# A change to a kernel

A Trainium2 kernel in Tile. Each change is traced through the code before it is run; then its result is given, and at the end why.

## The inputs

From the reference program:

~~~python
D_MODEL = 1024
BATCH = 1
SEQ = 512
DEPTH = 2
HEAD_DIM = 64
ROPE_DIM = HEAD_DIM // 4
ROPE_THETA = 500000.0
NORM_EPS = 1e-6
Q_BLOCK = 128
D_FF = 4 * D_MODEL
A_HEADS = 8
A_NOPE = HEAD_DIM - ROPE_DIM
A_KV_RANK = 256
IDX_HEADS = 8
IDX_DIM = 64
TOPK_MAX = 256
B_HEADS = 8
C_HEADS = 16
C_KV_GROUPS = 2
C_HPG = C_HEADS // C_KV_GROUPS
CMP_LEN = 32
CMP_STRIDE = 16
CMP_HIDDEN = 2 * HEAD_DIM
SEL_LEN = 64
SEL_N_MAX = 16
WINDOW = 512
N_BRANCH = 3
FORCE_SCORE = 1e4
AB_WIDTHS = (A_HEADS * HEAD_DIM, A_KV_RANK, ROPE_DIM, IDX_HEADS * IDX_DIM, IDX_DIM, IDX_HEADS,
             B_HEADS * HEAD_DIM, B_HEADS * HEAD_DIM, B_HEADS * HEAD_DIM, B_HEADS)
AB_IN = sum(AB_WIDTHS)
C_WIDTHS = (C_HEADS * HEAD_DIM,) + (C_KV_GROUPS * HEAD_DIM,) * 6 + (C_HEADS * N_BRANCH,)
C_IN = sum(C_WIDTHS)
MIX_WIDTH_AB = (A_HEADS + B_HEADS) * HEAD_DIM
MIX_WIDTH_C = C_HEADS * HEAD_DIM
N_EVEN = (DEPTH + 1) // 2
N_ODD = DEPTH // 2
DEPTH_2 = 1
CHUNK = 64
DA_HEADS = 4
DA_HEAD_DIM = 64
def setup_inputs(seed=0):
    out = dict(first_inputs(seed))
    for name, value in second_inputs(seed + 1).items():
        if name != "x":
            out[name + "_2"] = value
    return out
def setup_inputs(seed=0):
    import zlib
    import numpy as np
    out = dict(_drawn_inputs(seed))
    spreads = {}
    factors = {'a_kv_norm': 5.487,
     'a_kidx_norm': 2.954,
     'c_pe_k': 25.96,
     'c_pe_v': 5.017,
     'qn_g_2': 8.0,
     'kn_g_2': 5.425,
     'lam_q1_2': 5.761,
     'lam_k1_2': 5.164,
     'lam_q2_2': 10.753,
     'lam_k2_2': 2.804,
     'subln_g_2': 15.058,
     'sb_out_g_2': 13.511,
     'b_router_g_2': 21.704,
     'b_router_e_2': 23.264,
     'g_ffn_2': 5.74}
    for name, (base, spread) in spreads.items():
        noise = np.random.default_rng([zlib.crc32(name.encode()), seed]).standard_normal(out[name].shape)
        drawn = base * np.exp(spread * noise) if base else spread * noise
        out[name] = __import__('jax').numpy.asarray(drawn.astype(out[name].dtype))
    for name, factor in factors.items():
        out[name] = (out[name] * factor).astype(out[name].dtype)
    return out
~~~

## The kernel

This version passes the check below. Parts that the changes do not touch are left out, as marked.

~~~python
import math
from contextlib import ExitStack
import numpy as np
import concourse.bass as bass
import concourse.tile as tile
from concourse import mybir
from concourse._compat import with_exitstack
F32 = mybir.dt.float32
F32R = mybir.dt.float32r
I32 = mybir.dt.int32
AF = mybir.ActivationFunctionType
ALU = mybir.AluOpType
AX = mybir.AxisListType
PSUM = bass.MemoryType.PSUM
DRAM = bass.MemoryType.DRAM
S = 512
D = 1024
NT = 4
KD = 8
# ... lines 20 to 22 left out
SM0 = [('pv', 6), ('T', 4), ('max', 1), ('hi', 5), ('norm', 3), ('qk', 0), ('lo', 5), ('out', 7), ('exp', 2)]
SM1 = [('hi', 5), ('norm', 3), ('T', 4), ('max', 1), ('qk', 0), ('exp', 2), ('lo', 5), ('pv', 6), ('out', 8)]
CM = [('min', 2), ('sm', 3), ('qk', 1), ('out', 6), ('T', 5), ('sc', 0)]
DA = [('qk1', 0), ('hi', 6), ('pv', 7), ('max1', 1), ('T', 5), ('join', 4), ('scale', 3), ('lo', 6), ('exp1', 1)]
# ... lines 27 to 36 left out
VEC = {'attn0': (0, 3, 10, 12, 22, 27, 31), 'attn1': (1, 2, 4, 5, 6, 13, 20, 22, 26, 32, 33, 34, 36), 'attn2': (7, 10, 17, 20, 22, 25)}
BIG = 1e30
SCALE = 0.125
NE, CAP = 32, 64
# ... lines 41 to 53 left out
DB = 8
SW = 3
SLAGS = [('a', 5), ('ah', 5), ('sl', 3), ('pv', 7), ('cum', 4), ('qk', 0), ('min', 1), ('log', 1), ('max', 2), ('sh', 2), ('al', 6)]
SPV = 6
SRMS = (1, 3, 4, 5, 5, 7, 8)
DRMS = (0, 3, 4, 5, 6, 8, 8)
DSTAG = 6
SS = 5
SL = 6
SA = 2
DTAIL = 13
STAIL = 10
# ... lines 66 to 71 stand in the diff
def tile_kernel(ctx: ExitStack, tc: tile.TileContext, I, out, stage=None, start=None):
    nc = tc.nc
    pool = lambda name, bufs=1, **kw: ctx.enter_context(tc.tile_pool(name=name, bufs=bufs, **kw))
    phase = lambda name: tc.tile_pool(name=name, bufs=1, reuse_waits="tile")
    const = pool("const")
    big = pool("big")
    wpool = pool("wts")
    psum = pool("psum", 8, space=PSUM)
    small = pool("small", 2)
    dram = pool("dram", space=DRAM)
    ctx.enter_context(tc.manual_schedule())
    def ps(rows=128, cols=512):
        t = psum.tile([128, 512], F32, tag="ps", name="ps")
        return t[:rows, :cols]
# ... lines 86 to 90 left out
    load_x = lambda t: nc.sync.dma_start(x[:, t], I["x"][t * 128:(t + 1) * 128])
    for t in range(1 if start is None else NT):
        load_x(t)
    nc.gpsimd.dma_start(cst, I["const"][:, 0:640])
    def late_constants():
        nc.gpsimd.dma_start(rows, I["rows"].to_broadcast([128, NROWS]))
        nc.gpsimd.dma_start(cols, I["cols"])
        nc.gpsimd.dma_start(rtab.rearrange("p a t d -> p (a t d)"), I["const"][:, K_COS:K_COS + 128])
    nc.scalar.preload_act_table_set("natural_log_exp_and_others")
    ident = cst[:, K_ID:K_ID + 128]
# ... lines 101 to 123 stand in the diff
    order = ["attn0", "mlp0", "attn1", "mlp1", "fin", "attn2", "moe"]
    active = lambda name: start is None or order.index(name) > order.index(start)
    if active("attn0"):
        plan_start("attn0")
        plan_dense(I["wsm"], 0, KD, 0, 352)
        for c0 in (784, 1368, 1880, 2392, 0):
            plan_dense(w_ab, 0, KD, c0, 512)
        plan_dense(I["uk"], 0, 2, 0, 512)
        plan_dense(I["uv"], 0, 2, 0, 512)
        for c in range(2):
            plan_dense(I["ab_w_out"], 4, 4, c * 512, 512)
            plan_dense(I["ab_w_out"], 0, 4, c * 512, 512)
# ... lines 136 to 138 left out
    if active("attn1"):
        plan_start("attn1")
        for c0, n in ((1024, 512), (1536, 304), (0, 512), (512, 512)):
            plan_dense(w_c, 0, KD, c0, n)
        for c in range(2):
            plan_dense(I["c_w_out"], 0, KD, c * 512, 512)
        plan_end(2)
    if active("mlp1"):
        plan_mlp(I["mlp_w1"][1], I["mlp_w2"][1])
    if active("attn2"):
        plan_start("attn2")
        for c in range(6):
            plan_dense(I["w_in_2"], 0, KD, c * 512, 512)
        for c in range(2):
            plan_dense(I["w_o_2"], 0, KD, c * 512, 512)
        plan_end(2)
    raws, units = [], []
    pool_lo = [0]
# ... lines 157 to 191 stand in the diff
        i = taken[0]
# ... lines 193 to 198 stand in the diff
            nc.vector.tensor_tensor(lo, src, hi, ALU.subtract)
        else:
            nc.scalar.activation(hi, src, AF.Copy, scale=scale)
            nc.vector.scalar_tensor_tensor(lo, src, scale, hi, ALU.mult, ALU.subtract)
    def mm3(dst, ah, al, bh, bl, start, stop, **kw):
        nc.tensor.matmul(dst, ah, bh, start=start, stop=False, **kw)
        nc.tensor.matmul(dst, ah, bl, start=False, stop=False, **kw)
        nc.tensor.matmul(dst, al, bh, start=False, stop=stop, **kw)
    def rstd(ss, n, width):
        m = small.tile([128, 8], F32, tag="rs_m", name="rs_m", bufs=1)[:, :n]
# ... lines 209 to 218 left out
    def hand_over(pt, use):
        for t, p in enumerate(pt):
            if t == len(pt) // 2:
                weights(taken[0], nsplit)
            use(t, p)
    def tok_mm(p, t, u, nk, ah, al, unit):
        tt = slice(t * 128, (t + 1) * 128)
        passes = [(a[u + k], unit[0], k) for k in range(2) for a in (ah, al)] + [(ah[u + k], unit[1], k) for k in range(2)]
        for n, (a, w, k) in enumerate(passes):
            nc.tensor.matmul(p, a[:, tt], w[:, k], start=u == 0 and n == 0, stop=u == nk - 2 and n == 5)
    def chunks(a, nk):
        return a if isinstance(a, list) else [a[:, k] for k in range(nk)]
    def dense_tok(n, nk, ah, al, use, filler=None, fine=None, begun=None, before=None, ending=None, last=0):
        ah, al = chunks(ah, nk), chunks(al, nk)
        pt = begun or [ps(128, n) for _ in range(NT)]
        for u in range(4 if begun else 0, nk - 2 * last, 2):
            unit = next_unit()
            for t in range(NT):
                tok_mm(pt[t], t, u, nk, ah, al, unit)
                if fine:
                    fine()
            if u == nk - 2:
                hand_over(pt, use)
            if filler:
                filler()
        if last:
            got = [next_unit(1) for _ in range(last)]
            before()
            for t in range(NT):
                for u in range(last):
                    tok_mm(pt[t], t, nk - 2 * (last - u), nk, ah, al, got[u])
                use(t, pt[t])
                if t == 0:
                    weights(taken[0], nsplit)
                ending(t)
    def begin_tok(n, nk, ah, al, turn):
        ah, al = chunks(ah, nk), chunks(al, nk)
        pt = [ps(128, n) for _ in range(NT)]
        two = [next_unit(2), next_unit(1)]
        for t in range(NT):
            for u in range(2):
                tok_mm(pt[t], t, 2 * u, nk, ah, al, two[u])
# ... lines 261 to 263 left out
    def after(n, *jobs):
        left = [None] * n + list(jobs)
        def step():
            job = left.pop(0) if left else None
            if job:
                job()
        return step
    def T_mm(p, f, u, nk, bh, bl, unit, tt, start, **kw):
        ff = slice(f * 128, (f + 1) * 128)
        passes = [(unit[0], b, k) for k in range(2) for b in (bh, bl)] + [(unit[1], bh, k) for k in range(2)]
        for n, (w, b, k) in enumerate(passes):
            nc.tensor.matmul(p[:, tt], w[:, k, ff], b[:, u + k, tt], start=start and n == 0, stop=u == nk - 2 and n == 5, **kw)
    def dense_T(n, nk, bh, bl, use, filler=None, fine=None, begun=None):
        nf = n // 128
        pt = begun or [ps() for _ in range(nf)]
        for u in range(4 if begun else 0, nk, 2):
            unit = next_unit()
            for f in range(nf):
                T_mm(pt[f], f, u, nk, bh, bl, unit, slice(0, S), u == 0, skip_group_check=begun is not None)
                if fine:
                    fine()
            if u == nk - 2:
                hand_over(pt, use)
            if filler:
                filler()
    def begin_T(n, nk, bh, bl, turn):
        nf = n // 128
        pt = [ps() for _ in range(nf)]
        two = [next_unit(2), next_unit(1)]
        for t0, w in ((0, 1), (1, 1), (2, 2)):
            tt = slice(t0 * 128, (t0 + w) * 128)
            for u in range(2):
                for f in range(nf):
                    T_mm(pt[f], f, 2 * u, nk, bh, bl, two[u], tt, t0 == 0 and u == 0, skip_group_check=True)
# ... lines 298 to 300 left out
    class Norm:
        def __init__(self, grow, th, tl, room, grow2=None, roots=None, first=False):
            self.roots = roots
            self.th, self.tl, rows_ = th, tl, (grow,) if grow2 is None else (grow, grow2)
            self.ss = small.tile([128, 3 * NT], F32, tag="ss8", name="ss8", bufs=1)
            self.gains, xr = room[:len(rows_)], room[len(rows_):]
            self.xr = [xr[t % len(xr)] for t in range(NT)]
            for a, g in zip(self.gains, rows_):
                (nc.sync if first else nc.gpsimd).dma_start(a, I["gains"][g:g + 1].to_broadcast([128, D]))
                if first:
                    nc.vector.tensor_scalar(a, a, -0.5, None, op0=ALU.mult)
                else:
                    nc.scalar.activation(a, a, AF.Copy, scale=-0.5)
        def square(self, t, c, fresh=False):
            cc = slice(c * 512, c * 512 + 512)
            k = slice(2 * t + c, 2 * t + c + 1)
            nc.scalar.activation(self.xr[t if c or fresh else 0][:, cc], x[:, t, cc], AF.Square, accum_out=self.ss[:, k])
            if c == 0:
                nc.vector.tensor_scalar(self.ss[:, k], self.ss[:, k], 1.0 / D, EPS, op0=ALU.mult, op1=ALU.add)
        def times(self, dst, t, gain, ss, rest, amid=lambda: None):
# ... lines 321 to 327 left out
            amid()
            nc.vector.scalar_tensor_tensor(dst, x[:, t], n, gain, ALU.mult, ALU.mult)
        def scale(self, t, amid=lambda: None, late=lambda: None):
# ... lines 331 to 339 left out
        def turn(self, t):
            xr = self.xr[t]
            tt = slice(t * 128, (t + 1) * 128)
# ... lines 343 to 347 left out
    def rooms(tag, n, bufs):
        return [att.tile([128, D], F32, tag=tag, name="room", bufs=bufs) for _ in range(n)]
    def u_tiles():
        return [big.tile([128, KD, S], F32R, tag="T" + c, name="uT" + c) for c in "hl"]
# ... lines 352 to 355 left out
        norm = Norm(grow, *u_tiles(), rooms("t4", 4, T4), first=True)
# ... lines 357 to 366 left out
    def blocks_T(toks, c0, n=128):
# ... lines 368 to 372 left out
        return tuple(att.tile([128, S], F32R, tag=tag + s, name=tag + s, bufs=bufs) for s in "hl")
# ... lines 374 to 384 left out
    def rope_tok(lst):
        def use(t, p):
            q = att.tile([128, 512], F32, tag="qtok", name="qtok", bufs=4)
            nc.scalar.activation(heads_of(q)[:, :, 16:64], heads_of(p)[:, :, 16:64], AF.Copy)
            rope(heads_of(q), heads_of(p), t, 8)
            lst.append(q)
        return use
    class Pipeline:
        def __init__(self, items, hooks=None):
            self.items, self.hooks, self.at = items, hooks or {}, 0
            self.depth = max(lag for it in items for lag, _ in it) + 1
            self.n = len(items) + self.depth - 1
        def step(self):
            if self.at == self.n:
                return
            step, items = self.at, self.items
            self.at += 1
# ... lines 402 to 404 left out
            for j in range(max(0, step - self.depth + 1), min(step, len(items) - 1) + 1):
                for o, (lag, emit) in enumerate(items[j]):
                    if j + lag == step:
                        todo.append((o, emit))
            for _, emit in sorted(todo, key=lambda e: e[0]):
                emit()
        def run(self, leave=0):
            while self.at < self.n - leave:
                self.step()
    PARTS = (((0, 3),), ((0, 2), (0, 0)), ((0, 1), (1, 1)), ((1, 3),), ((1, 2), (1, 0)))
    def softmax_items(sched, parts, qk, in1, v, out, gate=None):
        items = []
        for n, part in enumerate(parts):
            later = {h for p in parts[n + 1:] for h, _ in p}
            items.append(softmax_item(sched, part, qk, in1, v, out, {h for h, _ in part} - later, gate))
        return items
    def softmax_item(sched, segs, qk, in1, v, out, ended, gate):
        st = {}
        n = len(segs)
        at, w = [], 0
        for _, i in segs:
            at.append(slice(w, w + (i + 1) * 128))
            w += (i + 1) * 128
        def s_qk():
            st["s"] = ps(128, w)
            qk(st["s"], [(h, i, a) for (h, i), a in zip(segs, at)])
        def s_max():
            st["nm"] = att.tile([128, 2], F32, tag="nm", name="nm", bufs=4)
            st["p"] = att.tile([128, S], F32, tag="P", name="P", bufs=PB)
            for c, ((h, i), a) in enumerate(zip(segs, at)):
                nc.vector.tensor_tensor_reduce(st["p"][:, a], st["s"][:, a], in1(h, i), 1.0, 3e38, ALU.add, ALU.min,
                                               st["nm"][:, c:c + 1])
        def s_exp():
            st["sm"] = att.tile([128, 2], F32, tag="sm", name="sm", bufs=4)
            for c, a in enumerate(at):
# ... lines 440 to 442 left out
        def s_norm():
            sm = st["sm"]
            nc.vector.reciprocal(sm[:, :n], sm[:, :n])
            for c, ((h, i), a) in enumerate(zip(segs, at)):
                p = st["p"][:, a]
                nc.gpsimd.tensor_scalar(p, p, sm[:, c:c + 1], 1.0 if gate is None else gate(h, i), op0=ALU.mult, op1=ALU.mult)
# ... lines 449 to 452 left out
        def s_hi():
            st["h"] = att.tile([128, S], F32R, tag="PTh", name="PTh", bufs=3)
            st["l"] = att.tile([128, S], F32R, tag="PTl", name="PTl", bufs=3)
            nc.scalar.activation(st["h"][:, :w], st["t"], AF.Copy)
        def s_lo():
            nc.vector.tensor_tensor(st["l"][:, :w], st["t"], st["h"][:, :w], ALU.subtract)
        def s_pv():
            for (h, i), a in zip(segs, at):
                o, empty, use = out(h)
                pv([(h, i)], [a], o(), v, st["h"], st["l"], empty, use is not None)
        def s_out():
            for h in sorted(ended):
                o, _, use = out(h)
                if use:
                    use(o())
        fs = dict(pv=s_pv, T=s_T, qk=s_qk, hi=s_hi, max=s_max, exp=s_exp, norm=s_norm, lo=s_lo, out=s_out)
        return [(lag, fs[n]) for n, lag in sched]
    def pv(segs, at, o, v, ph, pl, first=True, done=True):
        for (h, i), a in zip(segs, at):
            for j in range(i + 1):
                jj = slice(a.start + j * 128, a.start + (j + 1) * 128)
                vh, vl = v(h, j)
                mm3(o[:, i * 128:(i + 1) * 128], vh, vl, ph[:, jj], pl[:, jj],
                    first and j == 0, done and j == i, skip_group_check=True)
    def qk_pairs(q, k, extra=None):
        def qk(s, segs):
            for h, i, a in segs:
                w = (i + 1) * 128
                ii = slice(i * 128, w)
                (qh, ql), (kh, kl) = q(h), k(h)
                mm3(s[:, a], qh[:, ii], ql[:, ii], kh[:, h % 2, :w], kl[:, h % 2, :w], True, extra is None)
# ... lines 484 to 486 left out
    def evac_diag(kt, p):
        for c in range(2):
            cs = slice(c * 64, c * 64 + 64)
            split_evac(kt[0][cs, c], kt[1][cs, c], p[cs])
    def lazy(f):
        box = []
        def get():
            if not box:
                box.append(f())
            return box[0]
        return get
    def add_to_x(c):
        def add(t, p):
            xs = x[:, t, c * 512:(c + 1) * 512]
            nc.vector.tensor_tensor(xs, p, xs, ALU.add)
        return add
    def last_product(ah, al, room, tiles, last):
        if not upcoming:
            dense_tok(512, KD, ah, al, add_to_x(1))
            return
        grow, grow2, begin, n = upcoming[0]
        norm = Norm(grow, *tiles, room(), grow2)
        def ending(t):
            norm.square(t, 1)
            norm.scale(t, lambda: norm.turn(t - 2) if t >= 2 else None)
        def before():
            pool_lo[0] = 1
            for t in range(NT):
                norm.square(t, 0)
        dense_tok(512, KD, ah, al, add_to_x(1), before=before, ending=ending, last=last)
        pt = begin(n, KD, norm.th, norm.tl, norm.turn)
        seam.append((norm.th, norm.tl, pt))
# ... lines 519 to 543 stand in the diff
        else:
            nc.sync.dma_start(out[t * 128:(t + 1) * 128], x[:, t])
    def hslice(h):
        return slice(h % 2 * 64, h % 2 * 64 + 64)
    def layer_0():
        uh, ul, begun = entry(G_ATTN, begin_tok, 352)
        pool_lo[0] = 1
        ekr = att.tile([128, 128], F32R, name="ekr")
        rT = att.tile([128, S], F32R, name="rT")
        etmp = att.tile([128, 128], F32, name="etmp")
        lemat = att.tile([128, 128], F32, name="lemat")
# ... lines 555 to 557 left out
        nc.scalar.activation(ekr, etmp, AF.Copy)
        nc.scalar.activation(rT, cmask, AF.Copy, scale=0.0)
        nc.vector.memset(ones, 1.0)
        kd = []
        for f in range(4):
            kd.append(tuple(att.tile([128, 2, S], F32R, name=f"kd{f}{c}") for c in range(2)))
# ... lines 564 to 570 left out
        def use_small(t, p):
# ... lines 572 to 578 left out
            nc.scalar.activation(s[:, 0:256], p[:, 0:256], AF.Copy, scale=r[:, 0:1])
# ... lines 580 to 589 left out
            smt.append(s)
        dense_tok(352, KD, uh, ul, use_small, begun=begun)
        def small_T():
            for c in range(2):
                split_evac(ckT[0][:, c], ckT[1][:, c], blocks_T(smt, c * 128), cols[:, C_KV + c:C_KV + c + 1])
            evac_diag(kd[0], blocks_T(smt, 256))
            split_evac(rT[0:16], rT[32:48], blocks_T(smt, 384, 16))
# ... lines 597 to 599 left out
        def decay_rows():
# ... lines 601 to 605 left out
            nc.vector.scalar_tensor_tensor(lf, fz, 0.0, la, ALU.min, ALU.subtract)
# ... lines 607 to 615 left out
            nc.scalar.activation(cq, cmask, AF.Copy, scale=0.0, bias=1.0)
# ... lines 617 to 622 left out
            split_evac(ch, cl, p)
            split_evac(nh, nl, p, -1.0)
# ... lines 625 to 630 left out
        dense_tok(512, KD, uh, ul, rope_tok(qtok), after(1, small_T, decay_rows))
        qi = []
        def turn_qi():
            qi.append(pair_tiles("q", 4))
            split_evac(*qi[-1], blocks_T(qtok, (len(qi) - 1) * 128))
        score = [None] + [att.tile([128, (i + 1) * 128], F32, name=f"score{i}") for i in (1, 2, 3)]
        def idx_item(i, h):
# ... lines 638 to 643 left out
            def s_relu():
                st["r"] = att.tile([128, S], F32, tag="P", name="relu", bufs=PB)
                nc.scalar.activation(st["r"][:, :w], st["s"], AF.Relu)
            def s_acc():
                r, sc, wt = st["r"][:, :w], score[i], wi[:, i, h:h + 1]
                if h == 0:
                    nc.vector.scalar_tensor_tensor(sc, r, wt, cmask[:, 512 - w:], ALU.mult, ALU.subtract)
# ... lines 651 to 663 left out
        def some_topk(n=1):
            for _ in range(n):
                next(steps, None)
        def spread_topk(n):
            return after(0, *[lambda k=k: some_topk((k + 1) * n // 16 - k * n // 16) for k in range(16)])
        def some_scores():
            for _ in range(3):
                scoring.step()
        q_b = []
        def pair_out(lst, tag, scale, bufs):
            def use(f, p):
                lst.append(pair_tiles(tag, bufs))
                split_evac(*lst[-1], p, scale)
            return use
        def v_half():
            return tuple(att.tile([128, NT, 256], F32R, tag="t4", name="v" + s, bufs=T4) for s in "hl")
# ... lines 680 to 686 left out
        dense_tok(512, KD, uh, ul, v_b, fine=spread_topk(TK0[1]))
# ... lines 688 to 702 left out
        items = []
        parts = [[(h + a, i) for a, i in part] for h in range(0, 8, 2) for part in PARTS]
# ... lines 705 to 708 left out
        def prep_pair(f):
            def emit():
# ... lines 711 to 715 left out
                ff = slice(f * 128, (f + 1) * 128)
# ... lines 717 to 721 left out
        def prep_v(a):
            def emit():
# ... lines 724 to 726 left out
                for t in range(NT):
                    p = ps(128, 256)
                    tt = slice(t * 128, (t + 1) * 128)
# ... lines 730 to 750 left out
    def layer_1():
        pool_lo[0] = 1
        uh, ul, begun = entry(G_ATTN + 1, begin_tok, 512)
        cw = []
        for n in ("c_cmp_k_w1", "c_cmp_v_w1"):
            cw.append(att.tile([128, 16, 128], F32, tag="c8", name="cw", bufs=2))
# ... lines 757 to 767 left out
        kst = [[tuple(att.tile([128, S], F32R, name=f"kst{r}{g}{c}") for c in "hl") for g in range(2)] for r in range(2)]
# ... lines 769 to 779 left out
        def twice_T(toks, c):
            p = ps()
            for t in range(NT):
                src = toks[t][:, c].rearrange("p a d -> p (a d)")
# ... lines 784 to 794 left out
            c = att.tile([128, 4, 2, 64], F32, tag="t4", name="ctok", bufs=T4)
# ... lines 796 to 809 left out
        def q_half(c, filler=None, fine=None):
# ... lines 811 to 819 left out
                k = att.tile([128, 8, 2, 64], F32R, tag="t4", name="stk", bufs=T4)
# ... lines 821 to 837 left out
        def windows(kv):
            for ab in range(2):
                xw[kv, ab] = att.tile([128, 2, 32, 8], F32, tag="P", name="xw", bufs=PB)
            for g in range(2):
                p = twice_T(ctok, kv * 2 + g)
                for ab in range(2):
                    for half in range(2):
                        hs = slice(half * 64, half * 64 + 64)
                        src = p[hs].rearrange("p (n m two) -> p n m two", m=8, two=2)[:, :, :, half]
                        add = pe[hs, kv, ab * 8:ab * 8 + 8][:, None, :].to_broadcast([64, 32, 8])
                        nc.vector.tensor_tensor(xw[kv, ab][hs, g], src, add, ALU.add)
        dense_tok(512, KD, uh, ul, use_kv1, begun=begun)
# ... lines 850 to 884 left out
        def compressed():
            p = ps(128, 64)
            nc.tensor.matmul(p, kw2.rearrange("p a d -> p (a d)"), hid[0].rearrange("p g n -> p (g n)"), start=True, stop=True)
            for g in range(2):
                kcs.append([att.tile([128, 256], F32R, tag="kt" + c, name="kcs" + c, bufs=4) for c in "hl"])
# ... lines 890 to 910 left out
        def cmp_item(g, i0):
# ... lines 912 to 942 left out
            def s_out():
                dst = [a[:, 2 * g:2 * g + 2, i0 * 128:(i0 + 2) * 128].rearrange("p a (i n) -> p i a n", i=2) for a in pcT]
                split_evac(dst[0], dst[1], st["t"].rearrange("p (i a n) -> p i a n", i=2, a=2))
            first = [lambda: scores_T(g, 0), lambda: scores_T(g, 1)] if i0 == 0 else []
# ... lines 947 to 950 left out
        def started(h):
            o = ps(64)
            r = slice(h % 4 * 32, h % 4 * 32 + 32)
            mm3(o, vcs[0][r, h // 8], vcs[1][r, h // 8], pcT[0][r, h // 4], pcT[1][r, h // 4], True, False,
                skip_group_check=True, tile_position=(h % 4 * 32, 0))
# ... lines 956 to 968 left out
        items = [cmp_item(0, 0), cmp_item(0, 2)]
# ... lines 970 to 984 left out
    def final_norm():
        gb = att.tile([128, D], F32, name="gfin")
        nc.gpsimd.dma_start(gb, I["gains"][G_FIN:G_FIN + 1].to_broadcast([128, D]))
        for t in range(NT):
            sq = att.tile([128, D], F32, tag="fsq", name="fsq", bufs=2)
# ... lines 990 to 993 left out
    def layer_2():
# ... lines 995 to 1002 left out
        uh, ul, begun = entry(G_A2, begin_tok, 512)
        hot = att.tile([32, 640], F32, tag="t4", name="hot", bufs=T4)
        kd = []
        for f in range(4):
            kd.append(tuple(att.tile([128, 2, S], F32R, name=f"kd{f}{c}") for c in range(2)))
# ... lines 1008 to 1012 left out
        fr = att.tile([4, 640], F32, tag="t4", name="fr", bufs=T4)
        jm = sub.tile([128, 128], F32, name="jm")
        trow = att.tile([128, 384], F32, tag="t4", name="trow", bufs=T4)
# ... lines 1016 to 1049 left out
        def bias_read():
            for h in range(4):
                hankel.append(sub.tile([128, S], F32, tag="P", name="hankel", bufs=DB))
# ... lines 1053 to 1063 left out
        def normed(lst):
            def use(t, p):
                q = sub.tile([128, 512], F32, tag="P", name="qtok", bufs=DB)
                ss = att.tile([128, 8], F32, tag="ss8", name="ss8", bufs=2)
                nc.scalar.activation(q, p, AF.Square)
                nc.vector.tensor_reduce(ss, heads_of(q), AX.X, ALU.add)
                r = rstd(ss, 8, 64)
                nc.vector.tensor_tensor(heads_of(q), heads_of(p), r[:, :, None].to_broadcast([128, 8, 64]), ALU.mult)
                lst.append(q)
# ... lines 1073 to 1083 left out
            return tuple(att.tile([128, NT, 256], F32R, tag="t4", name="v" + s, bufs=T4) for s in "hl")
        def v_both(v):
            def use(t, p):
                if not v:
                    v.extend([v_half(), v_half()])
                for a in range(2):
                    split_evac(v[a][0][:, t], v[a][1][:, t], p[:, a * 256:(a + 1) * 256])
            return use
        vd, vs = [], []
        def columns(segs):
            at, w = [], 0
# ... lines 1095 to 1104 left out
                nc.gpsimd.tensor_tensor(st["sq"], st["o"], st["o"], ALU.mult)
# ... lines 1106 to 1115 left out
                nc.gpsimd.tensor_tensor(st["sq"], st["sq"], st["r"], ALU.mult)
# ... lines 1117 to 1121 left out
                nc.vector.scalar_tensor_tensor(st["sq"], st["o"], gcol, st["r"], ALU.mult, ALU.mult)
# ... lines 1123 to 1134 left out
        def da_part(segs, o, ended):
            st = {"p": {}}
            at, w = columns(segs)
# ... lines 1138 to 1197 left out
        dense_tok(512, KD, uh, ul, normed(dq), after(0, parameters, bias_rows), begun=begun)
        dense_tok(512, KD, uh, ul, normed(dk), fine=after(KF2[0], turn_q, turn_q, turn_q, turn_q, bias_read, *[None] * KF2[1], bias_tiles))
# ... lines 1200 to 1210 left out
        dense_T(512, KD, uh, ul, evac_q, fine=after(SF2[0], *[da.step] * 15))
# ... lines 1212 to 1214 left out
        def sb_items(h0):
            o, z, sp = [lazy(lambda: ps(64)), lazy(lambda: ps(64))], {}, {}
            parts = ((0, 1), (0, 3)), ((0, 2), (1, 2)), ((1, 1), (1, 3)), ((0, 0),), ((1, 0),)
            return [sb_item([(h0 + a, j) for a, j in part], o, z, sp, n == len(parts) - 1)
                    for n, part in enumerate(parts)]
        def sb_item(segs, o, z, sp, last):
            st = {}
            at, w = [], 0
# ... lines 1223 to 1245 left out
            def s_sl():
                lo = sub.tile([128, S], F32R, tag="sl", name="sl", bufs=SL)
# ... lines 1248 to 1250 left out
            def s_cum():
                for (h, j) in segs:
                    for c in range(2):
                        nc.tensor.matmul(z[h, j], ntri, sp[h, j][c], start=False, stop=True, skip_group_check=True)
                        for m in range(j + 1, NT):
                            nc.tensor.matmul(z[h, j][:, (m - j) * 128:], nones, sp[h, m][c], start=False, stop=True,
                                             skip_group_check=True)
# ... lines 1258 to 1266 left out
            def s_pv():
                for n, ((h, j), a) in enumerate(zip(segs, at)):
                    vh, vl = (v[:, j, h % 4 * 64:h % 4 * 64 + 64] for v in vs[h // 4])
                    mm3(o[h % 2]()[:, j * 128:], vh, vl, st["ah"][:, a], st["al"][:, a], j == (1 if h % 2 == 0 else 2), j == 0,
                        skip_group_check=True)
# ... lines 1272 to 1286 left out
        dense_tok(512, KD, uh, ul, v_both(vs), fine=after(SF2[1], *[sb.step] * SF2[2]))
        spare.append(big.tile([128, KD, S], F32, tag="Tl", name="spare"))
# ... lines 1289 to 1291 left out
        dense_tok(512, KD, oh, ol, add_to_x(0), fine=step)
# ... lines 1293 to 1311 left out
    def router(sub, product):
# ... lines 1313 to 1328 left out
        hh = big.tile([128, KD, S], F32R, tag="Th", name="h2h")
        hl = big.tile([128, KD, S], F32R, tag="Tl", name="h2l")
        htok.extend(a.rearrange("p (t c) n -> p t (c n)", t=NT) for a in (hh, hl))
        nc.vector.scalar_tensor_tensor(wr, wr, -0.5, gcol[:, :, None].to_broadcast([128, KD, 36]), ALU.mult, ALU.mult)
        def turn(t):
            for k in range(0, KD, 4):
# ... lines 1335 to 1337 left out
                dst = xT[:, k:k + 4, t * 128:(t + 1) * 128]
                src = p.rearrange("p (k n) -> p k n", k=4)
# ... lines 1340 to 1403 left out
        for s in range(NT):
            nc.tensor.matmul(p[:, (s + 1) * NE:].rearrange("p (t n) -> p t n", n=NE), ones,
                             m[:, s][:, None, :].to_broadcast([128, NT - s, NE]), start=False, stop=s == NT - 1,
                             skip_group_check=True)
# ... lines 1408 to 1419 left out
    def experts(sub, posT, ghl):
# ... lines 1421 to 1423 left out
        last = pairs - 1
# ... lines 1425 to 1430 left out
        tiles, used = [], [0]
        def load(n):
            while len(tiles) < min(n, len(stream)):
                c = RING[len(tiles) % len(RING)]
                pool_ = wpool if c in "rhl" else sub
                tiles.append(pool_.tile([128, 1024], F32, tag=WB[c][0], name="ew", bufs=WB[c][1]))
                nc.sync.dma_start(tiles[-1], stream[len(tiles) - 1])
# ... lines 1438 to 1495 left out
        def first(r):
# ... lines 1497 to 1544 left out
        def scatter(rs):
            for t in range(NT):
                for n in range(2):
                    p = ps()
                    nn = slice(n * 512, n * 512 + 512)
                    for j, r in enumerate(rs):
# ... lines 1551 to 1555 left out
                if rs[-1] == last:
# ... lines 1557 to 1564 left out
        load(len(RING))
        nc.scalar.activation(ghl[:, :, :, 0], gates, AF.Copy)
        nc.gpsimd.tensor_tensor(ghl[:, :, :, 1], gates, ghl[:, :, :, 0], ALU.subtract)
# ... lines 1568 to 1570 left out
        nc.scalar.activation(posT, p, AF.Copy)
        work.append(gather(0))
        drain("gather")
        for r in range(pairs + 1):
            if r < pairs:
                if r % 2 == 0:
                    drain("gather")
                    if r // 2 + 1 < NE // 4:
                        make_o(r // 2 + 1)
                        work.append(gather(r // 2 + 1))
                picking(r)
                first(r)
# ... lines 1583 to 1588 left out
        second(last)
# ... lines 1590 to 1598 left out
    def overflow(sub):
# ... lines 1600 to 1602 left out
        with tc.For_i(0, n, 1):
# ... lines 1604 to 1616 left out
            for name, rows_, c0, cols_ in (("w13", KD, 0, 512), ("w13", KD, 512, 512), ("w2_2", 4, 0, D)):
                w.append(sub.tile([128, rows_, cols_], F32, name=f"{name}{c0}"))
                src = I[name].rearrange("(e k p) n -> e p k n", e=NE, p=128)[:, :, :, c0:c0 + cols_]
                nc.sync.dma_start(w[-1], src[bass.ds(e, 1)].rearrange("o p k n -> p (o k) n"))
# ... lines 1621 to 1659 left out
            for c in range(2):
                cc = slice(c * 512, c * 512 + 512)
# ... lines 1662 to 1664 left out
                nc.vector.tensor_copy(y[:, cc], p)
                for t in range(NT):
                    p = ps()
                    nc.tensor.matmul(p, oT[:, t * 128:(t + 1) * 128], y[:, cc], start=True, stop=True)
                    nc.vector.tensor_tensor(x[:, t, cc], p, x[:, t, cc], ALU.add)
            finish()
    upcoming = []
    follows = {"attn0": ("mlp0", G_MLP, None, begin_T, 512), "mlp0": ("attn1", G_ATTN + 1, None, begin_tok, 512),
               "attn1": ("mlp1", G_MLP + 1, None, begin_T, 512), "mlp1": ("attn2", G_A2, G_FIN, begin_tok, 512), "attn2": ("moe", G_F2, None, None, 0)}
    for name, f in (("attn0", layer_0), ("mlp0", lambda: mlp(G_MLP)), ("attn1", layer_1), ("mlp1", lambda: mlp(G_MLP + 1)),
# ... lines 1675 to 1681 stand in the diff
            break
    if stage not in (None, "moe"):
        finish()
def _consts():
    c = np.zeros((128, NCONST), np.float32)
    p = np.arange(128)[:, None]
    m = np.arange(128)[None, :]
    c[:, K_ID:K_ID + 128] = p == m
    c[:, K_CM + 384:K_CM + 512] = np.where(m > p, np.float32(BIG), 0)
    c[:, K_LE:K_LE + 128] = p <= m
# ... lines 1692 to 1696 left out
    end = np.arange(32) * 16 + 31
    end[31] = 10 ** 6
    c[:, K_CMP:K_CMP + 128] = np.where(end[None, None, :] <= t[:, :, None], 0, np.float32(BIG)).reshape(128, 128)
# ... lines 1700 to 1718 left out
def _arrays(inputs):
    g = {k: np.asarray(v) for k, v in inputs.items()}
# ... lines 1721 to 1753 left out
    return {k: np.ascontiguousarray(v) for k, v in a.items()}
def kernel(**inputs):
# ... lines 1756 to 1759 left out
    ins = {k: nc.dram_tensor(k, v.shape, mybir.dt.from_np(v.dtype), kind="ExternalInput").ap()
           for k, v in arrays.items()}
# ... lines 1762 to 1766 left out
~~~

## The check

Each version is built for the chip and then run in the instruction-level simulator with its race detector on. The run must end, and the outputs must be finite and agree with the reference within bounds. A version can fail by a data race, a semaphore race, a deadlock, NaN or inf, wrong values, a read of memory that it has not written, or a refusal by the build. The simulator fills memory that was never written with NaN and refuses most reads of bytes that still belong to an earlier tile. Tile gives a tile its slot at its first write; tiles of one tag take their slots in the order in which the code first writes them, while other ready work may be reordered; a deadlock over slots is found when the kernel is built.

## Change 1, to the kernel above

~~~diff
--- before.py
+++ after.py
@@ -66,6 +66,8 @@
 WB = {'a': ('wa', 8), 'b': ('wb', 8), 'c': ('wc', 1), 'r': ('raw', 3), 'h': ('whi', 2), 'l': ('wlo', 2)}
 RING = 'bbbbbbbbrrrhhllaaaaaaaac'
 PAD = 496
+FRAW = 10
+FTILES = {'usum': 6, 'sum': 6, 'parth': 3, 'partl': 3, 'fwhi': 2, 'fwlo': 2}
 FILL1 = {2: 5, 5: 5, 7: 6}
 FILL2 = {1: 5, 3: 6}
 @with_exitstack
@@ -101,23 +103,61 @@
     cmask = cst[:, K_CM:K_CM + 512]
     def krows(w, k0, nk, c0, n):
         return w[k0 * 128:(k0 + nk) * 128, c0:c0 + n].rearrange("(k p) n -> p k n", p=128)
-    plan = []
-    def plan_dense(w, k0, nk, c0, n):
+    plan, made = [], []
+    def plan_dense(w, k0, nk, c0, n, roomy=False):
         for u in range(0, nk, 2):
-            plan.append((krows(w, k0 + u, 2, c0, n), 2, n))
+            made.append((len(plan) + 1, lambda i, r=len(plan): split_raw(i, r), False))
+            plan.append((krows(w, k0 + u, 2, c0, n), 2, n, roomy))
+    def plan_fast(w, k0, c0, pool_lows=()):
+        at = {}
+        for q, h in ((11, 0), (11, 1), (12, 0), (22, 0), (21, 0), (12, 1), (22, 1), (21, 1)):
+            at[q, h] = len(plan)
+            plan.append((krows(w, k0 + (q // 20) * 4 + 2 * h, 2, c0 + (q % 2 == 0) * 512, 512), 2, 512, True))
+        sums = {}
+        def less(dst, a, b):
+            nc.gpsimd.tensor_tensor(dst, a, b, ALU.subtract)
+        def t12(h):
+            less(raws[at[11, h]], raws[at[12, h]], raws[at[11, h]])
+            held[0] += 1
+            sums[h] = wpool.tile([128, 1024], F32, tag="raw", name="sum", bufs=nraw)
+            less(sums[h], raws[at[22, h]], raws[at[11, h]])
+        def t3(h):
+            less(raws[at[12, h]], raws[at[22, h]], raws[at[12, h]])
+        def t4(h):
+            less(raws[at[21, h]], raws[at[21, h]], sums[h])
+            held[0] -= 1
+        raw = lambda q: lambda h: raws[at[q, h]]
+        factors = (raw(11), raw(21), lambda h: sums[h], raw(11), raw(12), raw(22), raw(21))
+        then = {0: lambda: t12(0), 1: lambda: t12(1), 3: lambda: (t3(0), t3(1)), 5: lambda: (t4(0), t4(1))}
+        for n, f in enumerate(factors):
+            for h in range(2):
+                def make(i, n=n, f=f, h=h):
+                    split_fast(f(h), 2 * n + h in pool_lows)
+                    if n > 2:
+                        loose[0] -= 1
+                    then.get(2 * n + h, lambda: None)()
+                made.append((at[22 if n == 0 else 21, h] + 1, make, True))
+    lent_to = {}
     lent = set()
     quick = set()
     def plan_start(name):
-        quick.symmetric_difference_update(len(plan) + k for k in VEC[name])
+        quick.symmetric_difference_update(len(made) + k for k in VEC[name])
     def plan_end(n):
-        lent.update(range(len(plan) - n, len(plan)))
-        quick.update(len(plan) + k for k in (-4, -3, 2, 3))
+        lent.update(range(len(made) - n, len(made)))
+        quick.update(len(made) + k for k in (-4, -3, 2, 3))
     def plan_mlp(w1, w2):
         for g in range(4):
-            for c in range(2):
-                plan_dense(w1, 0, KD, g * 1024 + c * 512, 512)
-            for c in range(2):
-                plan_dense(w2, g * KD, KD, c * 512, 512)
+            if g:
+                plan_fast(w1, 0, g * 1024)
+            else:
+                for c in range(2):
+                    plan_dense(w1, 0, KD, c * 512, 512)
+            if g < 3:
+                plan_fast(w2, g * KD, 0, (7, 9, 11))
+            else:
+                for c in range(2):
+                    plan_dense(w2, g * KD, KD, c * 512, 512, True)
+        lent_to.update(zip(range(len(made) - 4, len(made)), ("fw%s", "fw%s", "usum", "usum")))
         plan_end(4)
     w_ab = I["ab_w_in"]
     w_c = I["c_w_in"]
@@ -157,35 +197,58 @@
     nraw, nsplit = 3, 2
     def ring(tag, i, bufs, dt):
         if tag != "raw" and i in lent:
+            if i in lent_to:
+                t = lent_to[i].replace("%s", tag[1:])
+                return att.tile([128, 1024], dt, tag=t, name=tag, bufs=FTILES[t])
             return att.tile([128, 1024], dt, tag="t4", name=tag, bufs=T4)
         return wpool.tile([128, 1024], dt, tag=tag, name=tag, bufs=bufs)
+    held, loose, fast_open = [0], [0], [False]
+    def room_for_load(n):
+        if plan[len(raws)][3]:
+            return fast_open[0] and loose[0] < FRAW
+        return held[0] < n
     def load():
-        src, k, n = plan[len(raws)]
-        raw = ring("raw", len(raws), nraw, F32)
+        src, k, n, roomy = plan[len(raws)]
+        assert room_for_load(nraw)
+        if roomy:
+            raw = att.tile([128, 1024], F32, tag="fraw", name="fraw", bufs=FRAW)
+            loose[0] += 1
+        else:
+            raw = ring("raw", len(raws), nraw, F32)
+            held[0] += 1
         nc.sync.dma_start(raw[:, :k * n].rearrange("p (k n) -> p k n", k=k), src)
         raws.append(raw)
     def weights(i_wanted, ahead):
-        end = len(plan)
-        while len(raws) < min(end, i_wanted + ahead + nraw - 1):
+        while len(units) < min(len(made), i_wanted + ahead):
+            need, make = made[len(units)][:2]
+            while len(raws) < need or (len(raws) < len(plan) and room_for_load(nraw)):
+                load()
+            make(len(units))
+        while len(raws) < len(plan) and room_for_load(nraw - 1):
             load()
-            if len(raws) - len(units) >= nraw:
-                split()
-        while len(units) < min(end, i_wanted + ahead):
-            split()
-    def split():
-        i = len(units)
-        _, k, n = plan[i]
+    def halves(raw, hi, lo, w, k):
+        nc.scalar.activation(hi[:, :w], raw[:, :w], AF.Copy)
+        v = lambda a: a[:, :w].rearrange("p (k n) -> p k n", k=k)
+        units.append((v(hi), v(lo)))
+    def split_raw(i, r):
+        _, k, n, roomy = plan[r]
         w = k * n
         hi = ring("whi", i, nsplit, F32R)
         lo = ring("wlo", i, nsplit, F32R)
-        nc.scalar.activation(hi[:, :w], raws[i][:, :w], AF.Copy)
+        halves(raws[r], hi, lo, w, k)
+        (loose if roomy else held)[0] -= 1
         if pool_lo[0] and (i % pool_lo[0] == 0) != (i in quick):
             for h in (slice(0, w // 2), slice(w // 2, w)):
-                nc.gpsimd.tensor_tensor(lo[:, h], raws[i][:, h], hi[:, h], ALU.subtract)
+                nc.gpsimd.tensor_tensor(lo[:, h], raws[r][:, h], hi[:, h], ALU.subtract)
         else:
-            nc.vector.tensor_tensor(lo[:, :w], raws[i][:, :w], hi[:, :w], ALU.subtract)
-        v = lambda a: a[:, :w].rearrange("p (k n) -> p k n", k=k)
-        units.append((v(hi), v(lo)))
+            nc.vector.tensor_tensor(lo[:, :w], raws[r][:, :w], hi[:, :w], ALU.subtract)
+    fasts = [0]
+    def split_fast(raw, on_pool):
+        a, t = (wpool, "w") if fasts[0] % 4 > 1 else (att, "fw")
+        hi, lo = (a.tile([128, 1024], F32R, tag=t + c, name="w" + c, bufs=nsplit) for c in ("hi", "lo"))
+        fasts[0] += 1
+        halves(raw, hi, lo, 1024, 2)
+        (nc.gpsimd if on_pool else nc.vector).tensor_tensor(lo, raw, hi, ALU.subtract)
     taken = [0]
     def next_unit(ahead=None):
         ahead = ahead or nsplit
@@ -193,6 +256,8 @@
         taken[0] += 1
         weights(i, ahead)
         return units[i]
+    def next_fast():
+        return next_unit(3 if made[min(taken[0] + 2, len(made) - 1)][2] else 2)
     def split_evac(hi, lo, src, scale=None):
         if scale is None:
             nc.scalar.activation(hi, src, AF.Copy)
@@ -519,25 +584,137 @@
     def out_proj(oh, ol, tail, room, tiles):
         dense_tok(512, KD, oh, ol, add_to_x(0), fine=after(0, *[tail.step] * 12))
         last_product(oh, ol, room, tiles, 2)
+    FAST = (("11", 0, True), ("12", 1, True), ("S2", 0, False), ("S1", 2, True), ("S3", 0, False), ("S4", 2, False), ("22", 0, False))
+    def fast_tile(tag, dt=F32):
+        return att.tile([128, 1024], dt, tag=tag, name=tag, bufs=FTILES[tag])
+    by4 = lambda a: a.rearrange("p (k n) -> p k n", k=4)
+    banks = lambda a: (a[:, 0:512], a[:, 512:1024])
+    def split_to(hi, lo, a):
+        nc.scalar.activation(hi, a, AF.Copy)
+        nc.vector.tensor_tensor(lo, a, hi, ALU.subtract)
+    def fast(factor, mms, use, amid=lambda n: None):
+        acc = {}
+        for n, (name, b, begins) in enumerate(FAST):
+            if begins:
+                acc[b] = [ps(), ps()]
+            amid(n)
+            a = factor(name)
+            for h in range(2):
+                unit = next_fast()
+                mms(acc[b], [p[:, 2 * h:2 * h + 2] for p in a], unit, begins and h == 0)
+            use(n, acc[b])
+    def mms_T(p, a, w, first):
+        for f in range(4):
+            dst = p[f // 2][:, f % 2 * 256:f % 2 * 256 + 256]
+            ff = slice(f * 128, f * 128 + 128)
+            passes = [(w[0], b, k) for k in range(2) for b in a] + [(w[1], a[0], k) for k in range(2)]
+            for n, (v, b, k) in enumerate(passes):
+                nc.tensor.matmul(dst, v[:, k, ff], b[:, k], start=first and f % 2 == 0 and n == 0, stop=n == 5,
+                                 skip_group_check=True)
+    def mms_tok(p, a, w, first):
+        for t in range(2):
+            tt = slice(t * 128, t * 128 + 128)
+            passes = [(b, w[0], k) for k in range(2) for b in a] + [(a[0], w[1], k) for k in range(2)]
+            for n, (b, v, k) in enumerate(passes):
+                nc.tensor.matmul(p[t], b[:, k, tt], v[:, k], start=first and n == 0, stop=n == 5, skip_group_check=True)
+    class Rows:
+        def __init__(self, tiles, k):
+            self.tiles, self.k = tiles, k
+        def __getitem__(self, at):
+            t = at[1]
+            h = t.start // 256
+            return by4(self.tiles[h])[:, self.k, t.start - h * 256:t.stop - h * 256]
     def mlp(grow):
         uh, ul, begun = entry(grow, begin_T, 512)
         pool_lo[0] = 0
+        fast_open[0] = True
+        quarter = lambda k, t: [a[:, 4 * k:4 * k + 4, 256 * t:256 * t + 256] for a in (uh, ul)]
+        u = {"11": quarter(0, 0), "12": quarter(1, 0), "22": quarter(1, 1)}
+        sums = {}
+        def add(dst, a, b, op=ALU.add):
+            nc.gpsimd.tensor_tensor(dst, a, b, op)
+        def u_sums():
+            f = {q: by4(fast_tile("sum" if q == "21" else "usum")) for q in ("21", "11", "22", "12")}
+            for q, a in f.items():
+                add(a, *(b.bitcast(F32) for b in (u[q] if q in u else quarter(0, 1))))
+            add(f["21"], f["11"], f["21"], ALU.subtract)
+            add(f["22"], f["22"], f["21"], ALU.subtract)
+            add(f["11"], f["22"], f["11"])
+            add(f["12"], f["12"], f["22"], ALU.subtract)
+            sums.update(S1=f["11"], S2=f["22"], S3=f["21"], S4=f["12"])
+        def u_split(name):
+            u[name] = quarter(0, 1) if name == "S1" else [by4(fast_tile("usum", F32R)) for _ in range(2)]
+            split_to(*u[name], sums[name])
         for g in range(4):
-            hh = att.tile([128, KD, S], F32R, tag="hh", name="hh")
-            hl = att.tile([128, KD, S], F32R, tag="hl", name="hl")
-            for c in range(2):
-                def act(f, p, c=c):
-                    r = att.tile([128, S], F32, tag="relu", name="relu", bufs=3)
-                    q = att.tile([128, S], F32, tag="sq", name="sq", bufs=3)
-                    nc.scalar.activation(r, p, AF.Relu)
-                    nc.vector.tensor_tensor(q, r, r, ALU.mult)
-                    split_evac(hh[:, c * 4 + f], hl[:, c * 4 + f], q)
-                dense_T(512, KD, uh, ul, act, begun=begun)
-                begun = None
-            dense_tok(512, KD, hh, hl, add_to_x(0))
-            if g < 3:
-                dense_tok(512, KD, hh, hl, add_to_x(1))
-        last_product(hh, hl, lambda: rooms("t4", 5, T4), u_tiles(), 4)
+            h, parts = {}, {}
+            last = g == 3
+            def square(q):
+                nc.vector.scalar_tensor_tensor(h[q], h[q], 0.0, h[q], ALU.max, ALU.mult)
+            def part(q):
+                tags = ("usum", "usum") if q == "21" else ("parth", "partl")
+                parts[q] = [fast_tile(c, F32R) for c in tags]
+                split_to(*parts[q], h[q])
+            if g == 0:
+                for c in "12":
+                    h["1" + c], h["2" + c] = fast_tile("sum"), fast_tile("sum")
+                    def act(f, p, c=c):
+                        for t in range(2):
+                            nc.scalar.activation(h["12"[t] + c][:, f * 256:f * 256 + 256], p[:, t * 256:t * 256 + 256], AF.Copy)
+                    dense_T(512, KD, uh, ul, act, begun=begun, filler=after(1, u_sums) if c == "1" else None)
+                    begun = None
+                    square("1" + c)
+                    square("2" + c)
+                    part("1" + c)
+            else:
+                got = {}
+                def use(n, p):
+                    if n in (0, 2, 3, 4):
+                        a = got[n] = fast_tile("sum")
+                        for d, b in zip(banks(a), p):
+                            nc.scalar.activation(d, b, AF.Copy)
+                        if n == 4:
+                            add(a, a, got[3])
+                            h["22"] = a
+                            square("22")
+                    elif n in (1, 5):
+                        q, a = ("11", got[0]) if n == 1 else ("12", got[2])
+                        for d, b in zip(banks(a), p):
+                            nc.vector.tensor_tensor(d, b, d, ALU.add)
+                        h[q] = a
+                        square(q)
+                        part(q)
+                    else:
+                        h["21"] = fast_tile("sum")
+                        for d, b in zip(banks(h["21"]), p):
+                            nc.scalar.activation(d, b, AF.Copy)
+                        square("21")
+                fast(u.get, mms_T, use)
+            if last:
+                part("22")
+                part("21")
+                hh, hl = ([Rows([parts[t + "12"[k // 4]][c] for t in "12"], k % 4) for k in range(KD)] for c in range(2))
+                dense_tok(512, KD, hh, hl, add_to_x(0))
+                fast_open[0] = False
+                last_product(hh, hl, lambda: rooms("sum", 5, FTILES["sum"]), u_tiles(), 4)
+                return
+            h["S2"] = fast_tile("sum")
+            nc.vector.tensor_tensor(h["21"], h["11"], h["21"], ALU.subtract)
+            nc.vector.tensor_tensor(h["S2"], h["22"], h["21"], ALU.subtract)
+            part("S2")
+            add(h["11"], h["S2"], h["11"])
+            add(h["12"], h["12"], h["S2"], ALU.subtract)
+            h["S1"], h["S3"], h["S4"] = h["11"], h["21"], h["12"]
+            def amid(n):
+                if 1 <= n < 5:
+                    part(("S1", "S3", "S4", "22")[n - 1])
+                if g == 0 and 2 <= n < 6:
+                    u_split(("S1", "S2", "S4", "S3")[n - 2])
+            into = ((0, 0), (0, 0), (0, 1), (1, 1), (1, 1), (0, 1), (1, 0))
+            def use_x(n, p):
+                t, c = into[n]
+                for k in range(2):
+                    add_to_x(c)(2 * t + k, p[k])
+            fast(lambda name: [by4(a) for a in parts[name]], mms_tok, use_x, amid)
     def finish(t=None):
         if t is None:
             nc.sync.dma_start(out.rearrange("(t p) d -> p t d", p=128), x)
@@ -1675,7 +1852,7 @@
                     ("fin", final_norm), ("attn2", layer_2), ("moe", moe)):
         upcoming[:] = [follows[name][1:]] if name in follows and stage not in (name, "fin") else []
         if active(name) and not (seam and name == "fin"):
-            T4 = {"attn1": 4, "attn2": 4, "attn0": 6}.get(name, 13)
+            T4 = {"attn1": 4, "attn2": 4, "attn0": 6}.get(name)
             with phase(name) as att:
                 f()
         if stage == name:
~~~

### Trace

1. Hunks in order.
- `FRAW`, `FTILES`: new SBUF tags `fraw`, `usum`, `sum`, `parth`, `partl`, `fwhi`, `fwlo`.
- Planner: `made` is split from `plan`; `plan_fast` holds eight raw half-quarters and makes 14 units. `plan_mlp` mixes dense and fast.
- `ring`, `load`, `weights`, `split_raw`, `split_fast`: the counters `held`, `loose`, `fast_open`; tags `raw`, `whi`, `wlo`, `fw*`.
- `next_fast`: a look-ahead of 3 units.
- `mlp`: rewritten as seven products over three pairs of PSUM tiles (tag `ps`).
- `T4` becomes `None` outside the attention layers.

2. Algebra of the weights. `t12` puts 12−11 into raw 11 (T1) and 22−T1 into `sums` (T2). `t3` puts 22−12 into raw 12 (T3). `t4` puts 21−T2 into raw 21 (−T4). Does any write precede the last read of the old value? B11 is split at n=0, before `t12` in the same `make`. B21 is split at n=1, and `t4` runs at index 5. Raw 12 is read by both `t12` calls (indices 0 and 1) before `t3` at index 3. Raw 22 is never changed. `sums` is split at indices 4 and 5, and only then does `t4` read it. The pairing is 11·B11, 12·B21, S2·T2, S1·T1, S3·T3, S4·B22, 22·(−T4).

3. Algebra of the results. Bank pair 0 collects P1, then U2=P1+P6, then U3=U2+P7, then U3−P4. Pair 1 holds P2. Pair 2 holds P5, then P5+P3. In `use`, `got[0]`+P2 is C11. `got[4]`+`got[3]` is U3+P5, C22. `got[2]` plus pair 2 is C12, and the last step is C21. `into` adds (0,0),(0,0),(0,1),(1,1),(1,1),(0,1),(1,0), the same combination. For activations, `u_sums` gives S3=A11−A21, S2=A22−S3, S1=S2+A11, S4=A12−S2, and the `h` lines repeat it. The signs agree.

4. Shapes. `krows(w, k0 + (q // 20) * 4 + 2 * h, 2, ...)` gives 21 rows +4 and column 0, and 22 rows +4 and column +512. In `mms_T`, bank f//2 holds columns f%2·256, so a `sum` tile is (f, 256 tokens), which `by4` reads back. `act` writes the same layout in group 0. `Rows` with token tile 3: start 384, h=1, columns 128..256 of `parts["2x"]`. These match, and `chunks` accepts a list.

5. PSUM bits. Does `start` on f even only spoil the odd half? The Trainium skill's PSUM page says a first matmul clears the written bits of the whole bank on its quadrants; f=1 then overwrites columns 256..511, and the second `h` adds. Later products use `begins` False and add. In `mms_tok` each bank has its own start. Mid-group reads by `use` are ordered against the next matmul through tile dependencies, and the same page allows a synchronised mid-group read. Six banks per call come out of the eight of tag `ps`. Each reused pair was read in an earlier emitted `use`.

6. Raw slots. Order is (11,0),(11,1),(12,0),(22,0),(21,0),(12,1),(22,1),(21,1). Unit 0 needs 4 loads and unit 1 needs 7, covering every operand of `t12`. `loose` falls at n=3..6 in both halves, eight times. Can release order disagree with slot order? It can: with ten slots, tile 13 may be emitted after n=4 while (22,0), loaded before (12,1), is held until n=5. If that load has to wait on sync, the n=5 split waits only for unit slots and loads already ahead of it, so there is no cycle. `sums` takes two of three `raw` slots when no dense raw is held: dense loads come behind eight more roomy loads, reachable only after `t4` dropped `held`. The assertion in `load` holds, since with `need` unmet earlier raws have been split.

7. Unit slots. `fasts % 4 > 1` alternates two units in `fw*`, two in `whi`/`wlo`. With look-ahead 3, unit i+2 replaces i−2, whose matmuls are emitted. Per layer 6·14=84 units, so the phase returns to 0. At i=82, `made[84]` is dense, look-ahead is 2; at i=83 unit 84 takes the slot of unit 82, already consumed. The four lent units take two `fw` pairs and four `usum`.

8. `usum` slots by hand: f11→0, f22→1, f12→2; S2→3,4; S4→5,0 (f11 was read at S1, n=2); S3→1,2 (f22 read at n=3, f12 at n=4). In group 3, `part("21")` and the lent units take the six slots, after the last fast call. S1 overwrites `quarter(0, 1)`, which no factor reads afterwards and which group 0's products and `u_sums` have finished with. Nothing stays live past six.

9. `sum` slots: h11→0, h21→1, f21→2 (`filler` runs after `hand_over`, whose `act` wrote h11 and h21), h12→3, h22→4, S2→5. Group 1 again first writes six `sum` tiles: `got[0]`, `got[2]`, `got[3]`, `got[4]`, h21 and S2; f21 in slot 2 is last read by the S3 split at n=5. Group 3 uses five, then `rooms("sum", 5, ...)` uses five of the six again, whose `part` calls came earlier. With begun, `after(1, u_sums)` is stepped at u=4 and u=6, so it does run.

10. `parth` with three slots: 11, 12, S2, then S1 at `amid(1)` over 11, S3 over 12, S4 over S2, 22 over S1. Each predecessor's product is emitted before `amid`. Group 3 keeps 11, 12, 22 here and 21 in `usum`.

11. Operands. Every GPSIMD operand is SBUF; PSUM reads are by ScalarE or VectorE, one PSUM input each. `scalar_tensor_tensor` with max 0 then times itself is relu squared.

12. `T4=None`: does a printed line use it in those phases? `lent` units of an mlp all go through `lent_to`. `entry`'s `rooms("t4", 4, T4)` belongs to a run without a seam; attn0 has 6. The moe body that might use T4 is left out.

13. Space. The mlp phase now holds 22·4096 + 10·4096 = 131072 bytes. `raw`, `whi`, `wlo` take 28672, `Th`/`Tl` 32768, `x` 16384: 208896. The skill's SBUF page gives about 208 KiB, leaving about 3,900. `cst` is 2560 and `rtab` 512 at fp32, leaving about 860 for `rows`, `cols`, `rs_m` (32), `ss8` (48, padded) and the other small tiles. `NROWS` and the `cols` width are left out, so this stays open: an overflow is possible but not shown.

14. Precision. The seven-product form adds fp32 cancellation, and the split keeps three passes. Later top-k choices could be sensitive, but no printed line shows a bound crossed.

15. Weighing: algebra, slots, banks and counters close. The riskiest new access is the in-place S1 split over `quarter(0, 1)`; the factors tuple of `FAST`, which never names 21, closes it. The open risk is the space margin, a build refusal, followed by precision. A pass is forecast.

Verdict before the run: it passes the check (chance of passing: 73 in 100).

### Result

The version passed the check. It also gave the right result on a Trainium2 chip.

## Why change 1 passed

A near version was refused by the build:

~~~text
AssertionError: scalar_tensor_tensor: in0 and in1 cannot both be in PSUM; an instruction reads at most one non-scalar input from PSUM (copy one to SBUF first)
  line 658, in mlp: dense_T(512, KD, uh, ul, act, begun=begun, filler=after(1, u_sums) if c == "1" else None)
  line 345, in dense_T: hand_over(pt, use)
  line 282, in hand_over: use(t, p)
  line 657, in act: nc.vector.scalar_tensor_tensor(h["12"[t] + c][:, f * 256:f * 256 + 256], q, 0.0, q, ALU.max, ALU.mult)
~~~

From that version to this one (the hunks that bear on the fault; 11 others are left out):

~~~diff
--- before.py
+++ after.py
@@ -629,33 +635,34 @@
             nc.gpsimd.tensor_tensor(dst, a, b, op)
         def u_sums():
-            f = {q: by4(t4()) for q in ("21", "22", "11", "12")}
+            f = {q: by4(fast_tile("sum" if q == "21" else "usum")) for q in ("21", "11", "22", "12")}
             for q, a in f.items():
-                add(a, *(u[q] if q in u else quarter(0, 1)))
-            add(f["22"], f["21"], f["22"])
+                add(a, *(b.bitcast(F32) for b in (u[q] if q in u else quarter(0, 1))))
             add(f["21"], f["11"], f["21"], ALU.subtract)
-            add(f["11"], f["22"], f["11"], ALU.subtract)
-            add(f["12"], f["12"], f["11"], ALU.subtract)
-            sums.update(S1=f["22"], S2=f["11"], S3=f["21"], S4=f["12"])
+            add(f["22"], f["22"], f["21"], ALU.subtract)
+            add(f["11"], f["22"], f["11"])
+            add(f["12"], f["12"], f["22"], ALU.subtract)
+            sums.update(S1=f["11"], S2=f["22"], S3=f["21"], S4=f["12"])
         def u_split(name):
-            u[name] = quarter(0, 1) if name == "S1" else [by4(t4(F32R)) for _ in range(2)]
+            u[name] = quarter(0, 1) if name == "S1" else [by4(fast_tile("usum", F32R)) for _ in range(2)]
             split_to(*u[name], sums[name])
         for g in range(4):
             h, parts = {}, {}
             last = g == 3
-            def square(q, src=None):
-                for d, p in zip(banks(h[q]), src) if src else ((h[q], h[q]),):
-                    nc.vector.scalar_tensor_tensor(d, p, 0.0, p, ALU.max, ALU.mult)
+            def square(q):
+                nc.vector.scalar_tensor_tensor(h[q], h[q], 0.0, h[q], ALU.max, ALU.mult)
             def part(q):
-                parts[q] = [t4(F32R) for _ in range(2)]
+                tags = ("usum", "usum") if q == "21" else ("parth", "partl")
+                parts[q] = [fast_tile(c, F32R) for c in tags]
                 split_to(*parts[q], h[q])
             if g == 0:
                 for c in "12":
-                    h["1" + c], h["2" + c] = t4(), t4()
+                    h["1" + c], h["2" + c] = fast_tile("sum"), fast_tile("sum")
                     def act(f, p, c=c):
                         for t in range(2):
-                            q = p[:, t * 256:t * 256 + 256]
-                            nc.vector.scalar_tensor_tensor(h["12"[t] + c][:, f * 256:f * 256 + 256], q, 0.0, q, ALU.max, ALU.mult)
+                            nc.scalar.activation(h["12"[t] + c][:, f * 256:f * 256 + 256], p[:, t * 256:t * 256 + 256], AF.Copy)
                     dense_T(512, KD, uh, ul, act, begun=begun, filler=after(1, u_sums) if c == "1" else None)
                     begun = None
+                    square("1" + c)
+                    square("2" + c)
                     part("1" + c)
             else:
@@ -678,6 +685,8 @@
                         part(q)
                     else:
-                        h["21"] = t4()
-                        square("21", p)
+                        h["21"] = fast_tile("sum")
+                        for d, b in zip(banks(h["21"]), p):
+                            nc.scalar.activation(d, b, AF.Copy)
+                        square("21")
                 fast(u.get, mms_T, use)
             if last:
~~~

The near version broke at the activation square, where both tensor inputs are one value. Now `nc.scalar.activation(h["12"[t] + c][:, f * 256:f * 256 + 256], p[:, t * 256:t * 256 + 256], AF.Copy)` first moves the product out of PSUM, and `nc.vector.scalar_tensor_tensor(h[q], h[q], 0.0, h[q], ALU.max, ALU.mult)` reads SBUF on both inputs.

The near version had `q = p[:, t * 256:t * 256 + 256]`, a PSUM slice, as both inputs inside `act`. Its message states the rule that decides the case: "an instruction reads at most one non-scalar input from PSUM". The Trainium skill's PSUM page gives the same limit for VectorE, and adds that trn2 reads the second input as zeros without an error. By that page the squares would have been silently wrong had the builder allowed them; not run.

`square("21", p)` in the near version had the same form, with `banks(h[q])` paired to PSUM banks. The build stopped before it, so that site is not run. It is now an `AF.Copy` per bank, then `square("21")`. The remaining VectorE instructions of the printed change take at most one input from PSUM; `nc.vector.tensor_tensor(d, b, d, ALU.add)`, for one, takes one from PSUM and one from SBUF.

The seven-product algebra also holds on recount.

The trace in hindsight. Step 11 decided it: "one PSUM input each" is exactly what the near version broke, though step 15 named another access, the in-place S1 split, as riskiest.

Step 9 is false in one phrase. For the slots of the rooms it says "whose `part` calls came earlier". One of them held `got[3]`, which has no `part`; its last reader is `add(a, a, got[3])`, also emitted earlier, so the conclusion stands.

Other numbers recount: 22 tiles plus 10 is 131072 bytes, the listed total 208896, and six fast calls give 84 units.

Step 13 rested on the left-out `NROWS` and `cols` width; the build accepted the space. Step 12 rested on the left-out moe body, step 14 on a guess about precision; the pass settles both for the tested inputs.

To carry over. When a change fuses relu and squaring into one two-input VectorE instruction, check where both inputs live: the same PSUM slice used twice already exceeds the limit of one PSUM input, so a copy to SBUF must come first.
